# A change to a kernel

A Trainium2 kernel in Tile for eight cores. Each change is traced through the code before it is run; then its result is given, and at the end why.

## The inputs

From the reference program:

~~~python
D_MODEL = 1024
BATCH = 1
SEQ = 1024
DEPTH = 1
N_MIXERS = 2
N_HYENA_LAYERS = (DEPTH + N_MIXERS - 1) // N_MIXERS
N_NA_LAYERS = DEPTH // N_MIXERS
GRID_W = 64
RMS_EPS = 1e-6
HY_SHORT_CONV = 3
HY_EMB_DIM = 33
HY_N_BANDS = (HY_EMB_DIM - 1) // 2
HY_FILTER_WIDTH = 64
HY_FAST_DECAY_PCT = 0.3
HY_SLOW_DECAY_PCT = 1.5
HY_DECAY_TARGET = 1e-2
NA_HEADS = 16
NA_HEAD_DIM = D_MODEL // NA_HEADS
NA_KH = 8
NA_KW = 16
FFN_HIDDEN = -(-8 * D_MODEL // (3 * 256)) * 256
kernel_name = "hybrid_hyena_natten_encoder"
_drawn_inputs = setup_float32
def setup_float32(seed: int = 0) -> dict:
    key = jax.random.key(0)
    ks = iter(jax.random.split(key, 40))
    nrm = lambda shape, scale: scale * jax.random.normal(next(ks), shape, jnp.float32)
    D, F, NH, NN = D_MODEL, FFN_HIDDEN, N_HYENA_LAYERS, N_NA_LAYERS
    base_decay = jnp.abs(jnp.linspace(math.log(HY_DECAY_TARGET) / HY_SLOW_DECAY_PCT,
                                      math.log(HY_DECAY_TARGET) / HY_FAST_DECAY_PCT, D, dtype=jnp.float32))
    return {
        "x": nrm((BATCH, SEQ, D), 1.0),
        "norm_mix": 1.0 + nrm((DEPTH, D), 0.02),
        "norm_ffn": 1.0 + nrm((DEPTH, D), 0.02),
        "norm_final": 1.0 + nrm((D,), 0.02),
        "hy_w_in": nrm((NH, D, 3 * D), D ** -0.5),
        "hy_b_in": nrm((NH, 3 * D), 0.02),
        "hy_conv_w": nrm((NH, HY_SHORT_CONV, 3 * D), HY_SHORT_CONV ** -0.5),
        "hy_conv_b": nrm((NH, 3 * D), 0.02),
        "hy_f_w1": nrm((NH, HY_EMB_DIM, HY_FILTER_WIDTH), HY_EMB_DIM ** -0.5),
        "hy_f_b1": nrm((NH, HY_FILTER_WIDTH), 0.02),
        "hy_f_w2": nrm((NH, HY_FILTER_WIDTH, HY_FILTER_WIDTH), HY_FILTER_WIDTH ** -0.5),
        "hy_f_b2": nrm((NH, HY_FILTER_WIDTH), 0.02),
        "hy_f_w3": nrm((NH, HY_FILTER_WIDTH, HY_FILTER_WIDTH), HY_FILTER_WIDTH ** -0.5),
        "hy_f_b3": nrm((NH, HY_FILTER_WIDTH), 0.02),
        "hy_f_freq": 1.0 + nrm((NH, HY_FILTER_WIDTH), 0.02),
        "hy_f_wout": nrm((NH, HY_FILTER_WIDTH, 2 * D), HY_FILTER_WIDTH ** -0.5),
        "hy_decay": base_decay * (1.0 + nrm((NH, 2, D), 0.05)),
        "hy_skip": nrm((NH, D), 0.5),
        "hy_w_out": nrm((NH, D, D), D ** -0.5),
        "hy_b_out": nrm((NH, D), 0.02),
        "na_w_qkv": nrm((NN, D, 3 * D), D ** -0.5),
        "na_b_qkv": nrm((NN, 3 * D), 0.02),
        "na_rpb": nrm((NN, NA_HEADS, 2 * NA_KH - 1, 2 * NA_KW - 1), 0.02),
        "na_w_o": nrm((NN, D, D), D ** -0.5),
        "na_b_o": nrm((NN, D), 0.02),
        "ffn_w_gate": nrm((DEPTH, D, F), D ** -0.5),
        "ffn_w_up": nrm((DEPTH, D, F), D ** -0.5),
        "ffn_w_down": nrm((DEPTH, F, D), F ** -0.5),
    }
def setup_float32(seed=0):
    import zlib
    import numpy as np
    out = dict(_drawn_inputs(seed))
    spreads = {}
    factors = {'norm_mix': 3.148,
     'norm_ffn': 12.898,
     'norm_final': 8.961,
     'hy_b_in': 3.52,
     'hy_conv_b': 3.364,
     'hy_f_b1': 8.0,
     'hy_f_b2': 8.0,
     'hy_f_b3': 8.0,
     'hy_f_freq': 8.0,
     'hy_decay': 3.354,
     'hy_b_out': 22.552}
    for name, (base, spread) in spreads.items():
        noise = np.random.default_rng([zlib.crc32(name.encode()), seed]).standard_normal(out[name].shape)
        drawn = base * np.exp(spread * noise) if base else spread * noise
        out[name] = __import__('jax').numpy.asarray(drawn.astype(out[name].dtype))
    for name, factor in factors.items():
        out[name] = (out[name] * factor).astype(out[name].dtype)
    return out
def setup_inputs():
    return {k: jnp.asarray(v).astype(jnp.bfloat16) for k, v in setup_float32(0).items()}
~~~

## The kernel

This version passes the check below. Lines that stand in the diff are not repeated here, as marked.

~~~python
import numpy as np
import ml_dtypes
from concourse import mybir
import concourse.bass as bass
from concourse.replica_groups import get_cc_xor_peer_info
BF = mybir.dt.bfloat16
F32 = mybir.dt.float32
ACT = mybir.ActivationFunctionType
ALU = mybir.AluOpType
EPS = 1e-6
ALL = [list(range(8))]
TWO_PI = 6.283185
MAGIC = 12582912.0
C8 = ("core_a", "core_b", "hbm")
NF = 4
# ... lines 16 to 22 stand in the diff
        "ffn_w_up": (None, None, "hbm"),
        "ffn_w_down": (None, "hbm", None),
    }
def _consts():
    bf = ml_dtypes.bfloat16
    n = np.arange(512)[:, None].astype(np.float64)
    j = np.arange(512)[None, :].astype(np.float64)
    th = np.pi * (2 * n + 1) * (4 * j + 1) / 4096.0
    mp = np.cos(th) + np.sin(th)
    mm = np.cos(th) - np.sin(th)
    perm = np.concatenate([np.arange(0, 512, 2), np.arange(1, 512, 2)])
    th1 = np.pi * (perm[:, None] + 1.0) * (4 * j + 1) / 2048.0
    cc, ss = np.cos(th1), np.sin(th1)
    def chunk(m):
        return m.reshape(4, 128, 512).transpose(1, 0, 2)
    fwd = np.stack([chunk(mp), chunk(mm)], axis=1)
    filt = np.stack([chunk(cc), chunk(ss)], axis=1)
    inv = np.stack([chunk(mp.T), chunk(mm.T)], axis=1)
    pos = np.concatenate([perm + 1, 1023 - perm])
    pos[1023] = 0
    L = 1024
    t = np.linspace(0.0, 1.0, L, dtype=np.float32).astype(np.float64)
    w = 2.0 * np.pi * np.arange(L) / L
# ... lines 46 to 67 stand in the diff
    K = _consts()
    dr = {k: nc.inline_tensor(v, name="cst_" + k) for k, v in K.items()}
    out = outs[0]
    class Ordered:
        def __init__(self, eng):
            self.eng = eng
        def __getattr__(self, name):
            f = getattr(self.eng, name)
            return lambda *a, **k: tc.keep_in_program_order(f(*a, **k))
# ... lines 77 to 89 stand in the diff
    def after(inst, *deps):
        for d in deps:
            tc.add_manual_dep(inst.ins, d.ins.name, mybir.DependencyInfo(mybir.DependencyClass.Sync, mybir.DependencyReason.DATA), reason="hold")
    def load(out_, in_, *deps):
        d = nc.sync.dma_start(out=out_, in_=in_)
        tc.keep_in_program_order(d)
# ... lines 96 to 219 stand in the diff
    gu = []
    def load_gu(q, *deps):
        f0, f1 = 256 * q, min(256 * q + 256, 1408)
        t = T([128, 2, 8, f1 - f0], BF, "gu%d" % q)
# ... lines 224 to 232 stand in the diff
    s1 = T([128, 1], F32, "s1")
    vec.tensor_scalar(out=s1[:], in0=colsM[:, 0:1], scalar1=1.0 / (2 * np.pi), scalar2=None, op0=ALU.mult)
# ... lines 235 to 291 stand in the diff
            p = bank("pc%d%d" % (g, hf))
            for k in range(3):
# ... lines 294 to 316 stand in the diff
            mm(ph[:, i, :], lhsT=h3[b0:b0 + 64, 128 * (c % 4):128 * (c % 4) + 128],
               rhs=wout2[b0:b0 + 64].rearrange("p a b -> p (a b)"), start=True, stop=True)
        vec.tensor_tensor(out=hh[:, 2 * q:2 * q + 2, :], in0=ph[:], in1=E[:, 2 * q:2 * q + 2, :], op=ALU.mult)
# ... lines 320 to 333 stand in the diff
    h1 = hh[:, :, 128:256]
    vec.tensor_tensor(out=RC[:, :, 0, :], in0=h0[:, 0:4], in1=h1[:, 0:4], op=ALU.add)
# ... lines 336 to 356 stand in the diff
            mm(psum_s[:], lhsT=ha[:, c, 128 * d:128 * d + 128], rhs=ones[:], start=(c == 0 and d == 0), stop=(c == 7 and d == 1))
    ssum = T([128, 1], F32, "ssum")
    vec.tensor_tensor(out=ssum[:], in0=psum_s[:], in1=h00a[:], op=ALU.add)
# ... lines 360 to 379 stand in the diff
    vec.tensor_copy(out=R1[:, :, 0, :], in_=psP[:])
    act.activation(out=R1[:, :, 1, :], in_=psM[:], func=ACT.Copy, scale=sgE)
    vec.tensor_copy(out=R2[:, :, 0, :], in_=psM[:])
    act.activation(out=R2[:, :, 1, :], in_=psP[:], func=ACT.Copy, scale=sgO)
    GR = T([128, 4, 2, 2, 128], BF, "GR")
    PQ = T([128, 4, 2, 256], BF, "PQ")
    def spectrum(jc):
        js = slice(128 * jc, 128 * jc + 128)
        pg = bank("pg%d" % jc, (128, 2, 2, 128))
        for par in range(2):
            for c in (2 * par, 2 * par + 1):
                mm(pg[:, par], lhsT=filt[:, 0, c, js], rhs=RC[:, c], start=(c == 2 * par), stop=False)
            for c in (2 * par, 2 * par + 1):
                mm(pg[:, par], lhsT=filt[:, 1, c, js], rhs=RS[:, c], start=False, stop=(c == 2 * par + 1))
        od = tmp.tile([128, 2, 128], F32, tag="od", name="od")
        act.copy(out=od[:], in_=pg[:, 1])
        vec.tensor_tensor(out=GR[:, jc, :, 0, :], in0=pg[:, 0], in1=od[:], op=ALU.add)
        vec.tensor_tensor(out=GR[:, jc, 0, 1, :], in0=od[:, 0], in1=pg[:, 0, 0], op=ALU.subtract)
        vec.tensor_tensor(out=GR[:, jc, 1, 1, :], in0=pg[:, 0, 1], in1=od[:, 1], op=ALU.subtract)
    def forward(jc):
        pp = bank("pp%d" % jc, (128, 2, 256))
        for q, R in enumerate((R1, R2)):
            for c in range(4):
                mm(pp[:, q, :], lhsT=fwd[:, q, c, 128 * jc:128 * jc + 128], rhs=R[:, c].rearrange("p a b -> p (a b)"), start=(c == 0), stop=(c == 3))
        act.copy(out=PQ[:, jc], in_=pp[:])
    U = T([128, 4, 3, 128], BF, "U")
    V = T([128, 4, 3, 128], BF, "V")
    def product(hj):
        js = slice(2 * hj, 2 * hj + 2)
        P, Q = PQ[:, js, 0, :], PQ[:, js, 1, :]
        Gr = GR[:, js, 0].rearrange("p j a b -> p j (a b)")
        Gn = GR[:, js, 1].rearrange("p j a b -> p j (a b)")
        t1 = tmp.tile([128, 2, 256], BF, tag="t1", name="t1")
        t2 = tmp.tile([128, 2, 256], BF, tag="t2", name="t2")
        vec.tensor_tensor(out=t1[:], in0=P, in1=Gr, op=ALU.mult)
        vec.tensor_tensor(out=t2[:], in0=Q, in1=Gn, op=ALU.mult)
        vec.tensor_tensor(out=U[:, js, 0:2, :], in0=t1[:].rearrange("p j (a b) -> p j a b", a=2), in1=t2[:].rearrange("p j (a b) -> p j a b", a=2), op=ALU.add)
        t3 = tmp.tile([128, 2, 256], BF, tag="t1", name="t3")
        t4 = tmp.tile([128, 2, 256], BF, tag="t2", name="t4")
        vec.tensor_tensor(out=t3[:], in0=Q, in1=Gr, op=ALU.mult)
        vec.tensor_tensor(out=t4[:], in0=P, in1=Gn, op=ALU.mult)
        vec.tensor_tensor(out=V[:, js, 0:2, :], in0=t3[:].rearrange("p j (a b) -> p j a b", a=2), in1=t4[:].rearrange("p j (a b) -> p j a b", a=2), op=ALU.subtract)
        vec.tensor_scalar(out=V[:, js, 2, :], in0=V[:, js, 1, :], scalar1=-1.0, scalar2=None, op0=ALU.mult)
        vec.tensor_scalar(out=U[:, js, 2, :], in0=U[:, js, 1, :], scalar1=-1.0, scalar2=None, op0=ALU.mult)
    for jc in range(4):
        spectrum(jc)
    forward(0)
    forward(1)
    product(0)
# ... lines 429 to 439 stand in the diff
        mm(p[:], lhsT=Dk[:], rhs=s[:, 0:512], start=True, stop=False)
        mm(p[:], lhsT=D[:], rhs=s[:, 512:1024], start=False, stop=False)
    def inv_m(jc):
        mm(ym[:], lhsT=V[:, jc, 0, :], rhs=inv[:, 1, jc, :], start=False, stop=False)
        mm(ym[:, 0::2], lhsT=U[:, jc, 1, :], rhs=inv[:, 0, jc, 0::2], start=False, stop=False)
        mm(ym[:, 1::2], lhsT=U[:, jc, 2, :], rhs=inv[:, 0, jc, 1::2], start=False, stop=(jc == 3))
    def inv_p(jc):
        mm(yp[:], lhsT=U[:, jc, 0, :], rhs=inv[:, 0, jc, :], start=False, stop=False)
        mm(yp[:, 0::2], lhsT=V[:, jc, 2, :], rhs=inv[:, 1, jc, 0::2], start=False, stop=False)
        mm(yp[:, 1::2], lhsT=V[:, jc, 1, :], rhs=inv[:, 1, jc, 1::2], start=False, stop=(jc == 3))
    for f, jc in ((inv_m, 0), (inv_m, 1), (inv_p, 0), (inv_p, 1), (inv_m, 2), (inv_m, 3), (inv_p, 2), (inv_p, 3)):
# ... lines 451 to 461 stand in the diff
        def pair_send(dst, src, sem):
            for arm in tc.SwitchCoreId([mybir.EngineType.Pool], n=128):
                i = get_cc_xor_peer_info(arm.logical, 1, node_id_4=arm.node_id_4)
                cc.remote_dma(dst, src, remote_sem=sem, pid=i.peer_pid, routing_id=i.peer_routing_id, dma_engine_mask=i.peer_dma_mask)
# ... lines 466 to 472 stand in the diff
        pms = bank("pms", (128, 1))
        for dc in range(8):
# ... lines 475 to 481 stand in the diff
        rbc = T([128, 128], F32, "rbc")
        def gate_up_mm(hc, rhs, n):
            w = gu[hc // 2]
            i = hc % 2
            pf = bank("pf", (128, 2, n))
            for m in range(2):
                for k in range(8):
                    mm(pf[:, m, :], lhsT=w[:, m, k, 128 * i:128 * i + 128], rhs=rhs(k), start=(k == 0), stop=(k == 7))
            return pf
        def gate_up_ev(pf, n, rb, dst):
            g_, u_ = pf[:, 0, :], pf[:, 1, :]
            if rb:
                gt = tmp.tile([128, 2, 128], F32, tag="gt", name="gt")
                vec.tensor_tensor(out=gt[:], in0=pf[:], in1=rbc[:].unsqueeze(1).broadcast_to([128, 2, 128]), op=ALU.mult)
                g_, u_ = gt[:, 0, :], gt[:, 1, :]
            sl = tmp.tile([128, 256], BF, tag="sl", name="sl")
            act.activation(out=sl[:, 0:n], in_=g_, func=ACT.Silu)
            vec.tensor_tensor(out=dst, in0=u_, in1=sl[:, 0:n], op=ALU.mult)
        own = lambda k: x1g[:, k, :]
        pf0 = gate_up_mm(0, own, 128)
        for dc in range(8):
            mm(pms[:], lhsT=sqT[:, dc, :], rhs=ones[:], start=(dc == 0), stop=(dc == 7))
        ms2 = T([128, 1], F32, "ms2")
# ... lines 505 to 515 stand in the diff
        pair_send(h2X[:, 1], h2X[:, 0], cc.sems[1])
        for q in range(3, 6):
            load_gu(q, h2i)
        wd = [T([128, n, 1024], BF, "wd%d" % i) for i, n in enumerate((4, 4, 3))]
        for i, n in enumerate((4, 4, 3)):
            load(wd[i][:], wdv[:, 4 * i:4 * i + n], h2i)
        gate_up_ev(pf0, 128, True, aT[:, 0, 0, :])
        gate_up_ev(pf1, 128, True, aT[:, 1, 0, :])
        for hc in range(2, NF):
            gate_up_ev(gate_up_mm(hc, own, 128), 128, True, aT[:, hc, 0, :])
        for hc in range(NF, 11):
            gate_up_ev(gate_up_mm(hc, lambda k: h2X[:, :, k, :], 256), 256, False, aT[:, hc].rearrange("p a b -> p (a b)"))
        for hc in range(NF):
            gate_up_ev(gate_up_mm(hc, lambda k: h2X[:, 1, k, :], 128), 128, False, aT[:, hc, 1, :])
        prs = T([128, 8, 128], BF, "prs")
        xr = T([128, 8, 128], F32, "xr")
        order = list(range(NF, 11)) + list(range(NF))
        def down(dst, dc, side, t0, t1):
            for n, hc in enumerate(order):
                mm(dst, lhsT=wd[hc // 4][:, hc % 4, 128 * dc:128 * dc + 128], rhs=aT[:, hc, side, t0:t1], start=(n == 0), stop=(n == 10))
        for i in range(2):
            cs = slice(4 * i, 4 * i + 4)
            pd = bank("pd%d" % i, (128, 4, 128))
            for d in range(4):
                down(pd[:, d, :], 4 * i + d, 1, 0, 128)
            act.copy(out=prs[:, cs], in_=pd[:])
            pair_send(prr[:, cs], prs[:, cs], cc.sems[2 + i])
        for i in range(2):
            cs = slice(4 * i, 4 * i + 4)
            vec.tensor_tensor(out=xr[:, cs], in0=x1T[:, cs], in1=prr[:, cs], op=ALU.add)
        x2T = T([128, 8, 128], F32, "x2T")
        x2g = T([128, 8, 128], BF, "x2g")
        sq3 = T([128, 8, 128], BF, "sq3")
        of = T([64, 2, 1024], BF, "of")
        ov = out[0].rearrange("(r t) d -> t r d", t=128)
        po = {}
        def rows_mm(t, i):
            t0, t1 = SETS[t]
            p = po[t, i] = bank("po%d%d" % (t, i), (128, 4, t1 - t0))
            for d in range(4):
                down(p[:, d, :], 4 * i + d, 0, t0, t1)
        def rows_ev(t, i):
            t0, t1 = SETS[t]
            cs = slice(4 * i, 4 * i + 4)
            vec.tensor_tensor(out=x2T[:, cs, t0:t1], in0=po[t, i][:], in1=xr[:, cs, t0:t1], op=ALU.add)
            act.activation(out=sq3[:, cs, t0:t1], in_=x2T[:, cs, t0:t1], func=ACT.Square, scale=1.0 / 32.0)
            vec.tensor_tensor(out=x2g[:, cs, t0:t1], in0=x2T[:, cs, t0:t1], in1=gfc[:, cs].unsqueeze(2).broadcast_to([128, 4, t1 - t0]), op=ALU.mult)
        def rows_out(t):
            t0, t1 = SETS[t]
            n = t1 - t0
            pm3 = bank("pm3%d" % t, (n, 1))
            for dc in range(8):
                mm(pm3[:], lhsT=sq3[:, dc, t0:t1], rhs=ones[:], start=(dc == 0), stop=(dc == 7))
            ms3 = T([n, 1], F32, "ms3%d" % t)
            vec.tensor_scalar(out=ms3[:], in0=pm3[:], scalar1=EPS, scalar2=None, op0=ALU.add)
            rs3 = T([n, 1], F32, "rs3%d" % t)
            pool.tensor_tensor(out=rs3[:], in0=ms3[:], in1=neg_half[0:n], op=ALU.pow)
            o = of[0:n, t, :]
# ... lines 574 to 580 stand in the diff
                else:
                    act.activation(out=o[:, 512:1024], in_=src, func=ACT.Copy, scale=rs3[:])
            for arm in tc.SwitchCoreId([mybir.EngineType.Pool], n=128):
                rank = arm.logical % 8
                if rank:
                    p = get_cc_xor_peer_info(arm.logical, rank, node_id_4=arm.node_id_4)
                    cc.remote_dma(oall[rank // 4][t0:t1, rank % 4, :], o, remote_sem=cc.sems[4 + 2 * t + rank // 4], pid=p.peer_pid, routing_id=p.peer_routing_id, dma_engine_mask=p.peer_dma_mask)
                else:
                    cc.wait_inc(cc.sems[4 + 2 * t], 48, acquire=[oall[0][t0:t1]])
                    cc.wait_inc(cc.sems[5 + 2 * t], 32, acquire=[oall[1][t0:t1]])
            load(ov[t0:t1, 0, :], o)
            load(ov[t0:t1, 1:4, :], oall[0][t0:t1, 1:4])
            load(ov[t0:t1, 4:8, :], oall[1][t0:t1])
        rows_mm(0, 0)
        rows_ev(0, 0)
        rows_mm(0, 1)
        rows_ev(0, 1)
        rows_mm(1, 0)
        rows_out(0)
        rows_ev(1, 0)
# ... lines 601 to 606 stand in the diff
~~~

## The check

Each version is built for the chip and then run in the instruction-level simulator with its race detector on. The run must end, and the outputs must be finite and agree with the reference within bounds. A version can fail by a data race, a semaphore race, a deadlock, NaN or inf, wrong values, a read of memory that it has not written, or a refusal by the build. The simulator fills memory that was never written with NaN and refuses most reads of bytes that still belong to an earlier tile. Tile gives a tile its slot at its first write; tiles of one tag take their slots in the order in which the code first writes them, while other ready work may be reordered; a deadlock over slots is found when the kernel is built.

## Change 1, to the kernel above

~~~diff
--- before.py
+++ after.py
@@ -16,7 +16,6 @@
 SETS = ((0, 64), (64, 128))
 def input_shard_spec():
     return {
-        "x": (None, C8, None),
         "hy_decay": (None, None, C8),
         "hy_skip": (None, C8),
         "ffn_w_gate": (None, None, "hbm"),
@@ -46,22 +45,21 @@
     bands = np.linspace(1e-4, 15, 16)
     feat = np.concatenate([t[:, None], np.cos(bands[None] * w[:, None]), -np.sin(bands[None] * w[:, None])], axis=1)
     feat = feat[pos].T
-    ft = np.zeros((112, 512), np.float32)
-    ft[0:33] = feat[:, 0:512]
-    ft[64:97] = feat[:, 512:1024]
-    c16 = np.zeros((128, 16), np.float32)
+    c0 = np.zeros((128, 592), np.float32)
+    c0[0:33, 0:512] = feat[:, 0:512]
+    c0[64:97, 0:512] = feat[:, 512:1024]
+    c16 = c0[:, 512:528]
     c16[:, 0:8] = -t[pos].reshape(8, 128).T
     p = np.arange(128)
     c16[:, 8] = np.where(p % 2 == 0, 1.0, -1.0)
     c16[:, 9] = -c16[:, 8]
     c16[:, 10] = -0.5
+    c0[:, 528:592] = np.eye(128).astype(bf).view(np.float32)
     return dict(
         fwd=np.ascontiguousarray(fwd).astype(bf),
         filt=np.ascontiguousarray(filt).astype(bf),
         inv=np.ascontiguousarray(inv).astype(bf),
-        feat=ft,
-        c16=c16,
-        ident=np.eye(128).astype(bf),
+        c0=c0,
     )
 def kernel(tc, ins, outs):
     nc = tc.nc
@@ -77,13 +75,20 @@
     vec, act, pool, pe = Ordered(nc.vector), Ordered(nc.scalar), Ordered(nc.gpsimd), Ordered(nc.tensor)
     sb = tc.alloc_tile_pool(name="sb", bufs=1)
     tmp = tc.alloc_tile_pool(name="tmp", bufs=2)
-    ps = tc.alloc_tile_pool(name="ps", bufs=8, space=bass.MemoryType.PSUM)
-    def bank(name, shape=(128, 512), dt=F32):
-        return ps.tile(list(shape), dt, tag="b", name=name)
+    psA = tc.alloc_tile_pool(name="psA", bufs=4, space=bass.MemoryType.PSUM)
+    psB = tc.alloc_tile_pool(name="psB", bufs=4, space=bass.MemoryType.PSUM)
+    turn = [0]
+    def bank(name, shape=(128, 512), dt=F32, pool=None):
+        if pool is None:
+            turn[0] += 1
+            pool = (psA, psB)[turn[0] % 2]
+        return pool.tile(list(shape), dt, tag="b", name=name)
+    def bankB(name, shape=(128, 512), dt=F32):
+        return bank(name, shape, dt, psB)
     share = {
-        "y1": "hh", "x1T": "hh", "xr": "ha", "h2X": "E", "aT": "win", "prr": "h", "prs": "hT", "PQ": "muk", "GR": "hm01",
-        "x2T": "hm01", "of": "muk", "x2g": "R1", "sq3": "R2", "x1g": "v", "sqT": "sq", "em": "feat",
-        "wd0": "filt", "wd1": "fwd", "oall0": "ev0", "oall1": "ev1",
+        "y1": "hh", "x1T": "hh", "xr": "ha", "h2X": "E", "aT": "win", "prr": "sq0", "prs": "sq1", "PQ": "muk", "GR": "hm01",
+        "x2T": "hm01", "of": "muk", "x2g": "R1", "sq3": "R2", "x1g": "v", "sqT": "sq2", "sq3t": "s", "sq4": "v", "sq5": "x0g", "sq6": "R1", "sq7": "R2",
+        "wd0": "filt", "wd1": "fwd", "oall0": "xT0", "oall1": "xT1",
     }
     def T(shape, dt, name):
         return sb.tile(list(shape), dt, name=name, tag=share.get(name, name))
@@ -96,124 +101,104 @@
         after(d, *deps)
         return d
     mm, tr = pe.matmul, pe.transpose
+    act.preload_act_table(ACT.Exp)
+    xT = [T([128, 4, 1024], BF, "xT%d" % i) for i in range(2)]
+    xv = ins["x"][0]
+    for i in range(4):
+        tc.keep_in_program_order(nc.sync.dma_start_transpose(out=xT[i // 2][:, 2 * (i % 2):2 * (i % 2) + 2, :], in_=xv[:, 256 * i:256 * i + 256]))
+    xc = lambda c: xT[c // 4][:, c % 4, :]
+    dec = T([128, 2, 128], BF, "dec")
+    act.dma_start(out=dec[:], in_=ins["hy_decay"][0:1].broadcast_to([128, 2, 128]))
+    c0 = T([128, 592], F32, "c0")
+    act.dma_start(out=c0[:], in_=dr["c0"][:, :])
+    pida = nc.scalar.partition_id()
+    cha = bass.ds(pida * 128, 128)
+    win = T([128, 8, 3, 128], BF, "win")
+    wv = ins["hy_w_in"][0].rearrange("(k p) (g c) -> p k g c", p=128, g=3)
+    for g in (2, 1):
+        act.dma_start(out=win[:, :, g, :], in_=wv[:, :, g, cha])
+    wout2 = T([128, 2, 128], BF, "wout2")
+    for h in range(2):
+        act.dma_start(out=wout2[64 * h:64 * h + 64], in_=ins["hy_f_wout"][0].rearrange("w (d c) -> w d c", d=2)[:, :, cha])
+    feat = c0[0:112, 0:512]
+    c16 = c0[:, 512:528]
+    ident = c0[:, 528:592].bitcast(BF)
+    sgE = c16[:, 8:9]
+    sgO = c16[:, 9:10]
+    neg_half = c16[:, 10:11]
+    w1d = T([112, 64], BF, "w1d")
+    w2d = T([128, 64], BF, "w2d")
+    w3d = T([128, 64], BF, "w3d")
+    rowsM = T([4, 128], BF, "rowsM")
+    rowsG = T([8, 128], BF, "rowsG")
+    rowsB = T([16, 128], BF, "rowsB")
+    rowsL = T([24, 128], BF, "rowsL")
+    vec.memset(w1d[:], 0.0)
     warm = T([128, 512], BF, "warm")
     vec.memset(warm[:], 1.0)
     def busy(n):
-        pb = bank("pb")
+        pb = bankB("pb")
         for _ in range(n):
             mm(pb[:], lhsT=warm[:, 0:128], rhs=warm[:], start=True, stop=True)
-    act.preload_act_table(ACT.Exp)
-    xt = T([128, 1024], BF, "xt")
-    load(xt[:], ins["x"][0])
-    rowsM = T([4, 128], BF, "rowsM")
+    def rowm(i, k):
+        pool.dma_start(out=rowsM[i:i + 1, :].rearrange("p (h c) -> p h c", h=2), in_=ins[k][0:1, :].unsqueeze(1).broadcast_to([1, 2, 64]))
+    for h in range(2):
+        pool.dma_start(out=w1d[64 * h:64 * h + 33, :], in_=ins["hy_f_w1"][0])
     for i, k in enumerate(("hy_f_freq", "hy_f_b1", "hy_f_b2", "hy_f_b3")):
-        load(rowsM[i:i + 1, :].rearrange("p (h c) -> p h c", h=2), ins[k][0:1, :].unsqueeze(1).broadcast_to([1, 2, 64]))
-    dec = T([128, 2, 128], BF, "dec")
-    act.dma_start(out=dec[:], in_=ins["hy_decay"][0:1].broadcast_to([128, 2, 128]))
-    c16 = T([128, 16], F32, "c16")
-    act.dma_start(out=c16[:], in_=dr["c16"][:, :])
-    ident = T([128, 128], BF, "ident")
-    act.dma_start(out=ident[:], in_=dr["ident"][:, :])
-    rowsG = T([8, 128], BF, "rowsG")
-    act.dma_start(out=rowsG[:], in_=ins["norm_mix"].rearrange("o (c p) -> (o c) p", p=128))
-    feat = T([112, 512], F32, "feat")
-    act.dma_start(out=feat[:], in_=dr["feat"][:, :])
+        rowm(i, k)
+    pool.dma_start(out=rowsG[:], in_=ins["norm_mix"].rearrange("o (c p) -> (o c) p", p=128))
+    for wd_, k in ((w2d, "hy_f_w2"), (w3d, "hy_f_w3")):
+        for h in range(2):
+            pool.dma_start(out=wd_[64 * h:64 * h + 64, :], in_=ins[k][0])
     pid = nc.sync.partition_id()
     ch = bass.ds(pid * 128, 128)
-    win = T([128, 8, 3, 128], BF, "win")
-    wv = ins["hy_w_in"][0].rearrange("(k p) (g c) -> p k g c", p=128, g=3)
-    for g in (2, 1, 0):
-        load(win[:, :, g, :], wv[:, :, g, ch])
-    rowsB = T([16, 128], BF, "rowsB")
+    load(win[:, :, 0, :], wv[:, :, 0, ch])
     load(rowsB[0:9, :], ins["hy_conv_w"].rearrange("o k (g c) -> (o k g) c", g=3)[:, ch])
     load(rowsB[9:12, :], ins["hy_b_in"].rearrange("o (g c) -> (o g) c", g=3)[:, ch])
     load(rowsB[12:15, :], ins["hy_conv_b"].rearrange("o (g c) -> (o g) c", g=3)[:, ch])
     load(rowsB[15:16, :], ins["hy_skip"][:, :])
-    wout2 = T([128, 2, 128], BF, "wout2")
-    for h in range(2):
-        load(wout2[64 * h:64 * h + 64], ins["hy_f_wout"][0].rearrange("w (d c) -> w d c", d=2)[:, :, ch])
-    w1d = T([112, 64], BF, "w1d")
-    w2d = T([128, 64], BF, "w2d")
-    w3d = T([128, 64], BF, "w3d")
-    rowsL = T([24, 128], BF, "rowsL")
-    vec.memset(w1d[:], 0.0)
-    for h in range(2):
-        pool.dma_start(out=w1d[64 * h:64 * h + 33, :], in_=ins["hy_f_w1"][0])
-    def late_rows():
-        for wd_, k in ((w2d, "hy_f_w2"), (w3d, "hy_f_w3")):
-            for h in range(2):
-                pool.dma_start(out=wd_[64 * h:64 * h + 64, :], in_=ins[k][0])
-    def later_rows():
-        pool.dma_start(out=rowsL[0:8, :], in_=ins["norm_ffn"].rearrange("o (c p) -> (o c) p", p=128))
-        pool.dma_start(out=rowsL[8:16, :], in_=ins["norm_final"].rearrange("(c p) -> c p", p=128))
-        pool.dma_start(out=rowsL[16:24, :], in_=ins["hy_b_out"].rearrange("o (c p) -> (o c) p", p=128))
-    sgE = c16[:, 8:9]
-    sgO = c16[:, 9:10]
-    neg_half = c16[:, 10:11]
     mask2 = T([128, 128], BF, "mask2")
     vec.memset(mask2[:], 0.0)
     vec.memset(mask2[0:64, 0:64], 1.0)
     vec.memset(mask2[64:128, 64:128], 1.0)
     ones = T([128, 1], BF, "ones")
     vec.memset(ones[:], 1.0)
-    ones32 = T([128, 128], F32, "ones32")
-    vec.memset(ones32[:], 1.0)
-    zt = [T([128, 1026], BF, "zt%d" % i) for i in range(2)]
-    for z in zt:
-        vec.memset(z[:, 0:1], 0.0)
-        vec.memset(z[:, 1025:1026], 0.0)
+    zero8 = T([128, 8], BF, "zero8")
+    vec.memset(zero8[:], 0.0)
+    busy(8)
     dabs = T([128, 256], F32, "dabs")
     dec2 = dec[:].rearrange("p a b -> p (a b)")
     vec.scalar_tensor_tensor(out=dabs[:], in0=dec2, scalar=-1.0, in1=dec2, op0=ALU.mult, op1=ALU.max)
-    sq = T([128, 1024], BF, "sq")
-    ms1 = T([128, 2], F32, "ms1")
-    act.activation(out=sq[:, 0:576], in_=xt[:, 0:576], func=ACT.Square, scale=1.0 / 32.0, accum_out=ms1[:, 0:1])
-    vec.scalar_tensor_tensor(out=sq[:, 576:1024], in0=xt[:, 576:1024], scalar=1.0 / 1024.0, in1=xt[:, 576:1024], op0=ALU.mult, op1=ALU.mult, accum_out=ms1[:, 1:2])
-    vec.scalar_tensor_tensor(out=ms1[:, 0:1], in0=ms1[:, 0:1], scalar=EPS, in1=ms1[:, 1:2], op0=ALU.add, op1=ALU.add)
-    rs1 = T([128, 1], F32, "rs1")
-    pool.tensor_tensor(out=rs1[:], in0=ms1[:, 0:1], in1=neg_half, op=ALU.pow)
-    late_rows()
     E = T([128, 8, 256], BF, "E")
     for c in range(8):
         act.activation(out=E[:, c], in_=dabs[:], func=ACT.Exp, scale=c16[:, c:c + 1])
     act.preload_act_table(ACT.Silu)
-    prG = bank("prG", (128, 8), BF)
-    tr(prG[:], rowsG[:], ident[0:8, 0:8])
-    g1c = T([128, 8], F32, "g1c")
-    vec.tensor_copy(out=g1c[:], in_=prG[:])
-    h = T([128, 1024], BF, "h")
-    vec.tensor_scalar(out=h[:], in0=xt[:], scalar1=rs1[:], scalar2=None, op0=ALU.mult)
-    pt = [bank("pt%d" % i, (128, 4, 128), BF) for i in range(2)]
-    for c in range(8):
-        tr(pt[c // 4][:, c % 4, :], h[:, 128 * c:128 * c + 128], ident[:])
-    hT = T([128, 8, 128], BF, "hT")
+    sq = [T([128, 1024], BF, "sq3t" if c == 3 else "sq%d" % c) for c in range(8)]
+    def square(c):
+        if c in (0, 3, 6):
+            vec.tensor_tensor(out=sq[c][:], in0=xc(c), in1=xc(c), op=ALU.mult)
+        elif c in (1, 4):
+            pool.tensor_tensor(out=sq[c][:], in0=xc(c), in1=xc(c), op=ALU.mult)
+        else:
+            act.activation(out=sq[c][:], in_=xc(c), func=ACT.Square)
+    identN = T([128, 128], BF, "identN")
+    pool.tensor_scalar(out=identN[:], in0=ident, scalar1=-1.0, scalar2=None, op0=ALU.mult)
+    filt = T([128, 2, 4, 512], BF, "filt")
+    load(filt[:], dr["filt"][:, :, :, :])
+    load(rowsL[0:8, :], ins["norm_ffn"].rearrange("o (c p) -> (o c) p", p=128))
+    load(rowsL[8:16, :], ins["norm_final"].rearrange("(c p) -> c p", p=128))
+    load(rowsL[16:24, :], ins["hy_b_out"].rearrange("o (c p) -> (o c) p", p=128))
+    xO = T([128, 8, 128], BF, "xO")
     for i in range(2):
-        cs = slice(4 * i, 4 * i + 4)
-        vec.tensor_tensor(out=hT[:, cs], in0=pt[i][:], in1=g1c[:, cs].unsqueeze(2).broadcast_to([128, 4, 128]), op=ALU.mult)
-    ev = [T([128, 8, 4, 128], BF, "ev%d" % i) for i in range(2)]
-    flag = T([128, 1], F32, "flag")
-    with tc.collective(replica_groups=ALL, shared_outs=[ev[0][:], ev[1][:]], sems=2) as cc:
-        for i in range(2):
-            inc = cc.remote_dma_broadcast_einops(ev[i][:], hT[:, 4 * i:4 * i + 4, :], remote_sem=cc.sems[i], repeat="R p c f -> S p R c f")
-            tc.keep_in_program_order(cc.last_trigger)
-            if i == 1:
-                sent = pool.memset(flag[:], 0.0)
-                later_rows()
-            cc.wait_inc(cc.sems[i], inc, acquire=[ev[i][:]])
-    identN = T([128, 128], BF, "identN")
-    pool.tensor_scalar(out=identN[:], in0=ident[:], scalar1=-1.0, scalar2=None, op0=ALU.mult)
-    ident32 = T([128, 128], F32, "ident32")
-    pool.tensor_copy(out=ident32[:], in_=ident[:])
-    filt = T([128, 2, 4, 512], BF, "filt")
-    load(filt[:], dr["filt"][:, :, :, :], sent)
+        load(xO[:, 4 * i:4 * i + 4, :], xT[i][:, :, ch])
     fwd = T([128, 2, 4, 512], BF, "fwd")
-    load(fwd[:], dr["fwd"][:, :, :, :], sent)
+    load(fwd[:], dr["fwd"][:, :, :, :])
     inv = T([128, 2, 4, 512], BF, "inv")
-    load(inv[:], dr["inv"][:, :, :, :], sent)
+    load(inv[:], dr["inv"][:, :, :, :])
     wo = T([128, 8, 1024], BF, "wo")
     wov = ins["hy_w_out"][0].rearrange("(k p) d -> p k d", p=128)
     for i in range(2):
-        load(wo[:, 4 * i:4 * i + 4], wov[:, 4 * i:4 * i + 4], sent)
+        load(wo[:, 4 * i:4 * i + 4], wov[:, 4 * i:4 * i + 4])
     wgv = ins["ffn_w_gate"][0].rearrange("(k p) f -> p k f", p=128)
     wuv = ins["ffn_w_up"][0].rearrange("(k p) f -> p k f", p=128)
     wdv = ins["ffn_w_down"][0].rearrange("(k p) d -> p k d", p=128)
@@ -224,9 +209,10 @@
         load(t[:, 0], wgv[:, :, f0:f1], *deps)
         load(t[:, 1], wuv[:, :, f0:f1], *deps)
         gu.append(t)
-    load_gu(0, sent)
-    load_gu(1, sent)
-    prM = bank("prM", (128, 4), BF)
+    load_gu(0)
+    load_gu(1)
+    load_gu(2)
+    prM = bankB("prM", (128, 4), BF)
     tr(prM[:], rowsM[:], ident[0:4, 0:4])
     colsM = T([128, 4], F32, "colsM")
     vec.tensor_copy(out=colsM[:], in_=prM[:])
@@ -235,57 +221,49 @@
     s2 = T([128, 3], F32, "s2")
     vec.tensor_scalar(out=s2[:], in0=colsM[:, 1:4], scalar1=s1[:], scalar2=None, op0=ALU.mult)
     wf = []
-    for i, (w, p) in enumerate(((w1d, 112), (w2d, 128), (w3d, 128))):
-        t = T([p, 2, 64], F32, "wf%d" % i)
+    def wfold(w, p):
+        t = T([p, 2, 64], F32, "wf%d" % len(wf))
         vec.tensor_tensor(out=t[:], in0=w[:].unsqueeze(1).broadcast_to([p, 2, 64]), in1=mask2[0:p].rearrange("p (a b) -> p a b", a=2), op=ALU.mult)
         wf.append(t)
-    cur = feat
     muk = T([128, 2, 512], F32, "muk")
     hm01 = T([128, 2, 512], F32, "hm01")
     h3 = T([128, 512], BF, "h3")
     hin = lambda l, c: feat[:, c] if l == 0 else hm01[:, l - 1, c]
-    def mlp(l):
+    pm = {}
+    def mlp_mm(l):
         for i in range(2):
             c = slice(256 * i, 256 * i + 256)
-            pm = bank("pm%d%d" % (l, i), (128, 256))
-            mm(pm[:], lhsT=wf[l][:].rearrange("p a b -> p (a b)"), rhs=hin(l, c), start=True, stop=True)
+            pm[i] = bankB("pm%d%d" % (l, i), (128, 256))
+            mm(pm[i][:], lhsT=wf[l][:].rearrange("p a b -> p (a b)"), rhs=hin(l, c), start=True, stop=True)
+    def mlp_act(l):
+        for i in range(2):
+            c = slice(256 * i, 256 * i + 256)
             u, k = muk[:, 0, c], muk[:, 1, c]
-            vec.tensor_scalar(out=u, in0=pm[:], scalar1=s1[:], scalar2=s2[:, l:l + 1], op0=ALU.mult, op1=ALU.add)
+            vec.tensor_scalar(out=u, in0=pm[i][:], scalar1=s1[:], scalar2=s2[:, l:l + 1], op0=ALU.mult, op1=ALU.add)
             vec.tensor_scalar(out=k, in0=u, scalar1=MAGIC, scalar2=MAGIC, op0=ALU.add, op1=ALU.subtract)
             vec.tensor_tensor(out=u, in0=u, in1=k, op=ALU.subtract)
             act.activation(out=hm01[:, l, c] if l < 2 else h3[:, c], in_=u, func=ACT.Sin, scale=TWO_PI)
-    mlp(0)
-    busy(2)
-    mlp(1)
-    prB = bank("prB", (128, 16), BF)
-    tr(prB[:], rowsB[:], ident[0:16, 0:16])
-    colsB = T([128, 16], F32, "colsB")
-    vec.tensor_copy(out=colsB[:], in_=prB[:])
-    dg = {}
-    for g in (2, 1, 0):
-        for k in range(3):
-            dg[g, k] = T([128, 128], BF, "dg%d%d" % (g, k))
-            pool.tensor_scalar(out=dg[g, k][:], in0=ident[:], scalar1=colsB[:, 3 * k + g:3 * k + g + 1], scalar2=None, op0=ALU.mult)
-    pxT = bank("pxT", (128, 8, 128), BF)
-    for c in range(8):
-        tr(pxT[:, c, :], xt[:, 128 * c:128 * c + 128], ident[:])
-    xT = T([128, 8, 128], BF, "xT")
-    act.copy(out=xT[:], in_=pxT[:])
     pz = {}
-    def inproj(g, i):
+    def inproj(g, c0_, c1_):
         for hf in range(2):
-            if i == 0:
-                pz[g, hf] = bank("pz%d%d" % (g, hf))
-            for c in range(4):
-                kc = 4 * i + c
-                mm(pz[g, hf][:], lhsT=win[:, kc, g, :], rhs=ev[i][:, 4 * hf:4 * hf + 4, c, :], start=(kc == 0), stop=(kc == 7))
-    def evict_z(g, z, eng):
+            if c0_ == 0:
+                pz[g, hf] = bank("pz%d%d" % (g, hf), pool=psA if g else psB)
+            for c in range(c0_, c1_):
+                mm(pz[g, hf][:], lhsT=win[:, c, g, :], rhs=xc(c)[:, 512 * hf:512 * hf + 512], start=(c == 0), stop=(c == 7))
+    g1c = T([128, 8], BF, "g1c")
+    def gain(g, eng):
+        eng.tensor_tensor(out=win[:, :, g, :], in0=win[:, :, g, :], in1=g1c[:].unsqueeze(2).broadcast_to([128, 8, 128]), op=ALU.mult)
+    ms1 = T([128, 2, 8], F32, "ms1")
+    def stats(i):
+        pst = bankB("pst%d" % i, (128, 8))
+        mm(pst[:], lhsT=warm[:, 0:128], rhs=zero8[:], start=True, stop=False)
+        for c in range(4 * i, 4 * i + 4):
+            for b in range(8):
+                mm(pst[:, b:b + 1], lhsT=sq[c][:, 128 * b:128 * b + 128], rhs=ones[:], start=False, stop=(c == 4 * i + 3 and b == 7))
+        return pst
+    def evict_z(g, z):
         for hf in range(2):
-            o = z[:, 1 + 512 * hf:513 + 512 * hf]
-            if eng[hf] == "a":
-                act.activation(out=o, in_=pz[g, hf][:], func=ACT.Identity, bias=colsB[:, 9 + g:10 + g])
-            else:
-                vec.tensor_scalar(out=o, in0=pz[g, hf][:], scalar1=colsB[:, 9 + g:10 + g], scalar2=None, op0=ALU.add)
+            vec.tensor_tensor(out=z[:, 1 + 512 * hf:513 + 512 * hf], in0=pz[g, hf][:], in1=rbc1[:, 512 * hf:512 * hf + 512], op=ALU.mult)
     def conv(g, z):
         pc = []
         for hf in range(2):
@@ -294,23 +272,62 @@
                 mm(p[:], lhsT=dg[g, k][:], rhs=z[:, 512 * hf + k:512 * hf + k + 512], start=(k == 0), stop=(k == 2))
             pc.append(p)
         return pc
-    busy(4)
-    inproj(2, 0)
-    mlp(2)
-    inproj(1, 0)
-    prL = bank("prL", (128, 24), BF)
-    tr(prL[:], rowsL[:], ident[0:24, 0:24])
-    colsL = T([128, 24], F32, "colsL")
-    vec.tensor_copy(out=colsL[:], in_=prL[:])
-    g2c, gfc, boc = colsL[:, 0:8], colsL[:, 8:16], colsL[:, 16:24]
-    p00 = bank("p00", (128, 1))
+    wfold(w1d, 112)
+    mlp_mm(0)
+    square(0)
+    square(1)
+    prG = bankB("prG", (128, 8), BF)
+    tr(prG[:], rowsG[:], ident[0:8, 0:8])
+    vec.tensor_copy(out=g1c[:], in_=prG[:])
+    gain(2, vec)
+    inproj(2, 0, 2)
+    mlp_act(0)
+    gain(1, vec)
+    wfold(w2d, 128)
+    inproj(1, 0, 2)
+    mlp_mm(1)
+    square(2)
+    mlp_act(1)
+    square(3)
+    wfold(w3d, 128)
+    inproj(2, 2, 4)
+    inproj(1, 2, 4)
+    mlp_mm(2)
+    gain(0, pool)
+    square(4)
+    square(5)
+    mlp_act(2)
+    square(6)
+    pst = stats(0)
+    vec.tensor_scalar(out=ms1[:, 0], in0=pst[:], scalar1=1.0 / 1024.0, scalar2=EPS, op0=ALU.mult, op1=ALU.add)
+    inproj(2, 4, 6)
+    inproj(1, 4, 6)
+    square(7)
+    prB = bankB("prB", (128, 16), BF)
+    tr(prB[:], rowsB[:], ident[0:16, 0:16])
+    colsB = T([128, 16], F32, "colsB")
+    vec.tensor_copy(out=colsB[:], in_=prB[:])
+    zt = [T([128, 1026], BF, "zt%d" % i) for i in range(3)]
+    for g in range(3):
+        vec.tensor_scalar(out=zt[g][:, 0:1026:1025], in0=colsB[:, 9 + g:10 + g].broadcast_to([128, 2]), scalar1=-1.0, scalar2=None, op0=ALU.mult)
+    cbias = T([128, 3], F32, "cbias")
+    vec.tensor_tensor(out=cbias[:], in0=colsB[:, 0:3], in1=colsB[:, 3:6], op=ALU.add)
+    vec.tensor_tensor(out=cbias[:], in0=cbias[:], in1=colsB[:, 6:9], op=ALU.add)
+    vec.tensor_tensor(out=cbias[:], in0=cbias[:], in1=colsB[:, 9:12], op=ALU.mult)
+    vec.tensor_tensor(out=cbias[:], in0=cbias[:], in1=colsB[:, 12:15], op=ALU.add)
+    dg = {}
+    for g in (2, 1):
+        for k in range(3):
+            dg[g, k] = T([128, 128], BF, "dg%d%d" % (g, k))
+            pool.tensor_scalar(out=dg[g, k][:], in0=ident, scalar1=colsB[:, 3 * k + g:3 * k + g + 1], scalar2=None, op0=ALU.mult)
+    p00 = bankB("p00", (128, 1))
     mm(p00[:], lhsT=wout2[64:128, 0, :], rhs=h3[64:128, 511:512], start=True, stop=True)
     h00 = T([128, 1], F32, "h00")
     vec.tensor_copy(out=h00[:], in_=p00[:])
     vec.memset(h3[64:128, 511:512], 0.0)
     hh = T([128, 8, 256], BF, "hh")
     for q in range(4):
-        ph = bank("ph%d" % q, (128, 2, 256))
+        ph = bankB("ph%d" % q, (128, 2, 256))
         for i in range(2):
             c = 2 * q + i
             b0 = 64 * (c // 4)
@@ -320,14 +337,33 @@
     v = T([128, 1024], BF, "v")
     s = T([128, 1024], BF, "s")
     x0g = T([128, 1024], BF, "x0g")
-    inproj(2, 1)
-    evict_z(2, zt[0], "aa")
+    inproj(2, 6, 8)
+    inproj(1, 6, 8)
+    pst = stats(1)
+    vec.scalar_tensor_tensor(out=ms1[:, 1], in0=pst[:], scalar=1.0 / 1024.0, in1=ms1[:, 0], op0=ALU.mult, op1=ALU.add)
+    rs1 = T([128, 8], F32, "rs1")
+    pool.tensor_tensor(out=rs1[:], in0=ms1[:, 1], in1=neg_half.broadcast_to([128, 8]), op=ALU.pow)
+    rs1h = T([128, 8], BF, "rs1h")
+    vec.tensor_copy(out=rs1h[:], in_=rs1[:])
     ha = T([128, 8, 256], BF, "ha")
     act.activation(out=ha[:], in_=hh[:], func=ACT.Abs)
     h00a = T([128, 1], F32, "h00a")
     act.activation(out=h00a[:], in_=h00[:], func=ACT.Abs)
-    inproj(1, 1)
-    evict_z(1, zt[1], "dd")
+    prL = bankB("prL", (128, 24), BF)
+    tr(prL[:], rowsL[:], ident[0:24, 0:24])
+    colsL = T([128, 24], F32, "colsL")
+    vec.tensor_copy(out=colsL[:], in_=prL[:])
+    g2c, gfc, boc = colsL[:, 0:8], colsL[:, 8:16], colsL[:, 16:24]
+    inproj(0, 0, 4)
+    rbc1 = T([128, 1024], F32, "rbc1")
+    for hf in range(2):
+        prb1 = bankB("prb1%d" % hf, (128, 4, 128))
+        for b in range(4):
+            mm(prb1[:, b, :], lhsT=rs1h[:, 4 * hf + b:4 * hf + b + 1].broadcast_to([128, 128]), rhs=ident, start=True, stop=True)
+        act.copy(out=rbc1[:, 512 * hf:512 * hf + 512], in_=prb1[:].rearrange("p a b -> p (a b)"))
+    inproj(0, 4, 8)
+    evict_z(2, zt[2])
+    evict_z(1, zt[1])
     RC = T([128, 4, 2, 128], BF, "RC")
     RS = T([128, 4, 2, 128], BF, "RS")
     h0 = hh[:, :, 0:128]
@@ -336,21 +372,24 @@
     pool.tensor_tensor(out=RS[:, :, 1, :], in0=h0[:, 0:4], in1=h1[:, 0:4], op=ALU.subtract)
     pool.tensor_tensor(out=RS[:, :, 0, :], in0=h0[:, 4:8], in1=h1[:, 4:8], op=ALU.add)
     vec.tensor_tensor(out=RC[:, :, 1, :], in0=h0[:, 4:8], in1=h1[:, 4:8], op=ALU.subtract)
-    pc = conv(2, zt[0])
+    pc = conv(2, zt[2])
     for hf in range(2):
-        act.activation(out=v[:, 512 * hf:512 * hf + 512], in_=pc[hf][:], func=ACT.Identity, bias=colsB[:, 14:15])
+        act.activation(out=v[:, 512 * hf:512 * hf + 512], in_=pc[hf][:], func=ACT.Identity, bias=cbias[:, 2:3])
     pc = conv(1, zt[1])
-    vec.scalar_tensor_tensor(out=s[:, 0:512], in0=pc[0][:], scalar=colsB[:, 13:14], in1=v[:, 0:512], op0=ALU.add, op1=ALU.mult)
-    vec.scalar_tensor_tensor(out=s[:, 1023:511:-1], in0=pc[1][:], scalar=colsB[:, 13:14], in1=v[:, 512:1024], op0=ALU.add, op1=ALU.mult)
-    for i in range(2):
-        inproj(0, i)
-    evict_z(0, zt[0], "aa")
+    vec.scalar_tensor_tensor(out=s[:, 0:512], in0=pc[0][:], scalar=cbias[:, 1:2], in1=v[:, 0:512], op0=ALU.add, op1=ALU.mult)
+    vec.scalar_tensor_tensor(out=s[:, 1023:511:-1], in0=pc[1][:], scalar=cbias[:, 1:2], in1=v[:, 512:1024], op0=ALU.add, op1=ALU.mult)
+    evict_z(0, zt[0])
+    y1 = T([128, 1024], F32, "y1")
+    pool.tensor_scalar(out=y1[:], in0=zt[0][:, 1:1025], scalar1=colsB[:, 3:4], scalar2=cbias[:, 0:1], op0=ALU.mult, op1=ALU.add)
+    pool.scalar_tensor_tensor(out=y1[:], in0=zt[0][:, 0:1024], scalar=colsB[:, 0:1], in1=y1[:], op0=ALU.mult, op1=ALU.add)
+    pool.scalar_tensor_tensor(out=x0g[:, 0:512], in0=zt[0][:, 2:514], scalar=colsB[:, 6:7], in1=y1[:, 0:512], op0=ALU.mult, op1=ALU.add)
+    pool.scalar_tensor_tensor(out=x0g[:, 1023:511:-1], in0=zt[0][:, 514:1026], scalar=colsB[:, 6:7], in1=y1[:, 512:1024], op0=ALU.mult, op1=ALU.add)
     yrecv = T([128, 8, 128], BF, "yrecv")
     h2X = T([128, 2, 8, 128], BF, "h2X")
     prr = T([128, 8, 128], BF, "prr")
     oall = [T([128, 4, 1024], BF, "oall%d" % i) for i in range(2)]
     for o in oall:
-        pool.memset(o[:], 0.0)
+        pool.memset(o[:].rearrange("p a b -> p (a b)").bitcast(F32), 0.0)
     psum_s = bank("ps_s", (128, 1))
     for c in range(8):
         for d in range(2):
@@ -360,20 +399,17 @@
     ginv = T([128, 1], F32, "ginv")
     vec.reciprocal(out=ginv[:], in_=ssum[:])
     vec.tensor_scalar(out=ginv[:], in0=ginv[:], scalar1=1.0 / 2048.0, scalar2=None, op0=ALU.mult)
-    gw = T([128, 4], F32, "gw")
-    for i, c in enumerate((0, 3, 6, 12)):
-        vec.tensor_tensor(out=gw[:, i:i + 1], in0=ginv[:], in1=colsB[:, c:c + 1], op=ALU.mult)
     dcol = T([128, 1], F32, "dcol")
     vec.scalar_tensor_tensor(out=dcol[:], in0=colsB[:, 15:16], scalar=ssum[:], in1=h00[:], op0=ALU.mult, op1=ALU.add)
     Dk = T([128, 128], BF, "Dk")
-    pool.tensor_scalar(out=Dk[:], in0=ident[:], scalar1=dcol[:], scalar2=1024.0, op0=ALU.mult, op1=ALU.mult)
+    pool.tensor_scalar(out=Dk[:], in0=ident, scalar1=dcol[:], scalar2=1024.0, op0=ALU.mult, op1=ALU.mult)
     Dn = T([128, 128], BF, "Dn")
-    pool.tensor_scalar(out=Dn[:], in0=ident[:], scalar1=dcol[:], scalar2=-1024.0, op0=ALU.mult, op1=ALU.mult)
+    pool.tensor_scalar(out=Dn[:], in0=ident, scalar1=dcol[:], scalar2=-1024.0, op0=ALU.mult, op1=ALU.mult)
     psP = bank("psP", (128, 4, 128))
     psM = bank("psM", (128, 4, 128))
     for p, idn in ((psP, ident), (psM, identN)):
         for c in range(4):
-            mm(p[:, c, :], lhsT=s[:, 128 * c:128 * c + 128], rhs=ident[:], start=True, stop=False)
+            mm(p[:, c, :], lhsT=s[:, 128 * c:128 * c + 128], rhs=ident, start=True, stop=False)
             mm(p[:, c, :], lhsT=s[:, 512 + 128 * c:640 + 128 * c], rhs=idn[:], start=False, stop=True)
     R1 = T([128, 4, 2, 128], BF, "R1")
     R2 = T([128, 4, 2, 128], BF, "R2")
@@ -429,11 +465,6 @@
     forward(2)
     forward(3)
     product(1)
-    y1 = T([128, 1024], F32, "y1")
-    act.activation(out=y1[:], in_=zt[0][:, 1:1025], func=ACT.Identity, scale=gw[:, 1:2], bias=gw[:, 3:4])
-    vec.scalar_tensor_tensor(out=y1[:], in0=zt[0][:, 0:1024], scalar=gw[:, 0:1], in1=y1[:], op0=ALU.mult, op1=ALU.add)
-    vec.scalar_tensor_tensor(out=x0g[:, 0:512], in0=zt[0][:, 2:514], scalar=gw[:, 2:3], in1=y1[:, 0:512], op0=ALU.mult, op1=ALU.add)
-    vec.scalar_tensor_tensor(out=x0g[:, 1023:511:-1], in0=zt[0][:, 514:1026], scalar=gw[:, 2:3], in1=y1[:, 512:1024], op0=ALU.mult, op1=ALU.add)
     yp = bank("yp")
     ym = bank("ym")
     for p, D in ((ym, Dn), (yp, Dk)):
@@ -451,11 +482,11 @@
         f(jc)
     busy(7)
     em = T([128, 512], F32, "em")
-    act.copy(out=em[:], in_=ym[:])
+    act.activation(out=em[:], in_=ym[:], func=ACT.Copy, scale=ginv[:])
     ysend = T([128, 1024], BF, "ysend")
     yt = T([128, 1024], BF, "yt")
-    vec.tensor_tensor(out=yt[:, 0:512], in0=yp[:], in1=em[:], op=ALU.add)
-    vec.tensor_tensor(out=yt[:, 512:1024], in0=yp[:], in1=em[:], op=ALU.subtract)
+    vec.scalar_tensor_tensor(out=yt[:, 0:512], in0=yp[:], scalar=ginv[:], in1=em[:], op0=ALU.mult, op1=ALU.add)
+    vec.scalar_tensor_tensor(out=yt[:, 512:1024], in0=yp[:], scalar=ginv[:], in1=em[:], op0=ALU.mult, op1=ALU.subtract)
     vec.tensor_tensor(out=ysend[:, 0:512], in0=yt[:, 0:512], in1=x0g[:, 0:512], op=ALU.mult)
     ysi = vec.tensor_tensor(out=ysend[:, 1023:511:-1], in0=yt[:, 512:1024], in1=x0g[:, 512:1024], op=ALU.mult)
     with tc.collective(replica_groups=ALL, shared_outs=[yrecv[:], h2X[:], prr[:], oall[0][:], oall[1][:]], sems=8, alternate_barrier_sems=True) as cc:
@@ -466,7 +497,6 @@
             cc.wait_inc(sem, 16, acquire=[dst])
         inc = cc.remote_dma_broadcast_einops(yrecv[:], ysend[:].rearrange("p (s f) -> p s f", s=8), remote_sem=cc.sems[0], rearrange="R p S f -> S p R f")
         cc.wait_inc(cc.sems[0], inc, acquire=[yrecv[:]])
-        load_gu(2, ysi)
         x1T = T([128, 8, 128], F32, "x1T")
         x1g = T([128, 8, 128], BF, "x1g")
         sqT = T([128, 8, 128], BF, "sqT")
@@ -475,7 +505,7 @@
             pw = bank("pw%d" % dc, (128, 128))
             for r in range(8):
                 mm(pw[:], lhsT=wo[:, r, 128 * dc:128 * dc + 128], rhs=yrecv[:, r, :], start=(r == 0), stop=(r == 7))
-            vec.scalar_tensor_tensor(out=x1T[:, dc, :], in0=pw[:], scalar=boc[:, dc:dc + 1], in1=xT[:, dc, :], op0=ALU.add, op1=ALU.add)
+            vec.scalar_tensor_tensor(out=x1T[:, dc, :], in0=pw[:], scalar=boc[:, dc:dc + 1], in1=xO[:, dc, :], op0=ALU.add, op1=ALU.add)
             vec.tensor_scalar(out=x1g[:, dc, :], in0=x1T[:, dc, :], scalar1=g2c[:, dc:dc + 1], scalar2=None, op0=ALU.mult)
             act.activation(out=sqT[:, dc, :], in_=x1T[:, dc, :], func=ACT.Square, scale=1.0 / 32.0)
         aT = T([128, 11, 2, 128], BF, "aT")
@@ -505,11 +535,11 @@
         vec.tensor_scalar(out=ms2[:], in0=pms[:], scalar1=EPS, scalar2=None, op0=ALU.add)
         rs2 = T([128, 1], F32, "rs2")
         pool.tensor_tensor(out=rs2[:], in0=ms2[:], in1=neg_half, op=ALU.pow)
-        dgr = T([128, 128], F32, "dgr")
-        vec.tensor_scalar(out=dgr[:], in0=ident32[:], scalar1=rs2[:], scalar2=None, op0=ALU.mult)
+        rs2h = T([128, 1], BF, "rs2h")
+        vec.tensor_copy(out=rs2h[:], in_=rs2[:])
         pf1 = gate_up_mm(1, own, 128)
         prb = bank("prb", (128, 128))
-        mm(prb[:], lhsT=ones32[:], rhs=dgr[:], start=True, stop=True)
+        mm(prb[:], lhsT=rs2h[:].broadcast_to([128, 128]), rhs=ident, start=True, stop=True)
         act.copy(out=rbc[:], in_=prb[:])
         for i in range(2):
             h2i = vec.tensor_tensor(out=h2X[:, 0, 4 * i:4 * i + 4, :], in0=x1g[:, 4 * i:4 * i + 4, :], in1=rbc[:].unsqueeze(1).broadcast_to([128, 4, 128]), op=ALU.mult)
@@ -574,7 +604,7 @@
             for i in range(2):
                 pt3 = bank("pt3%d%d" % (t, i), (n, 4, 128), BF)
                 for d in range(4):
-                    tr(pt3[:, d, :], x2g[:, 4 * i + d, t0:t1], ident[:])
+                    tr(pt3[:, d, :], x2g[:, 4 * i + d, t0:t1], ident)
                 src = pt3[:].rearrange("p a b -> p (a b)")
                 if i == 0:
                     vec.tensor_scalar(out=o[:, 0:512], in0=src, scalar1=rs3[:], scalar2=None, op0=ALU.mult)
@@ -601,6 +631,7 @@
         rows_mm(1, 1)
         rows_ev(1, 1)
         rows_out(1)
-    ps.release()
+    psB.release()
+    psA.release()
     tmp.release()
     sb.release()
~~~

### Trace

**Step 1, the hunks.**
- Spec: `x` is whole on each core.
- `_consts`: feat, c16 and the identity are packed into `c0` [128, 592] float32.
- Pools: eight banks become `psA` and `psB`, four each, with a `turn` counter. `share` is rewritten (sq0 to sq7, prr, prs, sqT, oall0 on xT0, oall1 on xT1), and `em` gets its own tag.
- Prologue: four DMA transposes fill xT0 and xT1, loads move to the ACT and Pool queues, the first collective goes, and `xO` arrives.
- `load_gu(2)` moves up; `sent` and `load_gu(2, ysi)` go.
- Norm: squares, `stats`, `rs1h`, `rbc1`; the gain is folded into `win`.
- The biases move to `cbias`, with zt edges at -b. The third conv moves to Pool.
- `gw` goes and `ginv` moves to `em` and `yt`. `x1T` reads `xO`; `prb` uses `rs2h`; `ident` becomes an AP.

**Step 2, packed constants.** Does `c16 = c0[:, 512:528]` reach `c0`? It is a numpy view, so its writes land there. The 128x128 bf16 identity viewed as float32 is 128x64, exactly columns 528:592. `.bitcast(BF)` restores [128,128]. Rows 33:64 and 97:112 of feat are zero, and `vec.memset(w1d[:], 0.0)` covers the same rows of w1d before the Pool DMAs. No NaN enters the K=112 matmul.

**Step 3, transposes.** `xv[:, 256*i:256*i+256]` is [1024,256] bf16 from DRAM to SBUF [128,2,1024]. The trips i=0,1 fill xT[0] chunks 0:2 and 2:4, and i=2,3 fill xT[1]. All four are on the SP queue, so there is one transposing stream. The Trainium skill's page "DMA: Bandwidth & Descriptors" asks for HWDGE, a 2-byte dtype, partitions a multiple of 16 and an SBUF destination; each holds. Exact argument shapes of the builder call remain unseen.

**Step 4, own tokens.** `load(xO[:, 4*i:4*i+4, :], xT[i][:, :, ch])` takes tokens 128*pid onward. yrecv on core S holds token slice S (`R p S f -> S p R f`), and `ch` already matches the C8 shards in channel slicing. The addition in `x1T` is aligned.

**Step 5, norm statistics.** `pst` is opened by warm x zero8 with start=True, which writes 0 in all 8 columns. Then c=0,b=0 adds to column 0, c=1,b=4 to column 4, and c=3,b=7 ends. No second start clears the bits. ms1[:,0] = sum/1024 + EPS, and the second half adds sum/1024. The power gives rs1[p,b] for token 128b+p. In `prb1`, out[m,n] = sum_k rs1h[k]*I[k,n] = rs1h[n], placed at 512hf+128b+n: the right token. Each of the four starts in the bank is a finished group, so clearing its bits loses nothing. Bf16 rounding of rs1 is about 0.2 to 0.4 percent, the size of the rounding `h` already had.

**Step 6, gain and bias.** g1c[p,c] is norm_mix[128c+p], and win[p,k,g,·] is multiplied by g1c[p,k]. inproj(2,0,2) follows gain(2), inproj(1) follows gain(1), and inproj(0) follows gain(0, pool). Is the missing bias recovered? With z' = z - b, the conv loses b(w0+w1+w2). cbias[g] = (colsB[g]+colsB[3+g]+colsB[6+g])*colsB[9+g]+colsB[12+g] restores it. True padding 0 becomes -b, written at columns 0 and 1025 by `0:1026:1025`. Channels g=2 and g=1 use cbias 2:3 and 1:2. The Pool path uses colsB 3 for the middle tap, 0 for the left and 6 for the right, matching 3k+g with g=0.

**Step 7, ginv.** The old factor sat in x0g. Now em = ym*ginv and yt = yp*ginv ± em, then times x0g. That is the same product, and ginv is written before.

**Step 8, tags.** s: sq3t, then s. v: sq4, v, x1g. x0g: sq5, x0g. R1: sq6, R1, x2g. R2: sq7, R2, sq3. The last reader of any square is stats(1), issued before every successor. `sq[3]` takes the name "sq3t", so it does not meet the later "sq3". y1 now starts earlier on hh; the hh readers (ha, RC, RS) all stand above it, and the RS ones precede it on Pool too. The oall memsets wait for xT's readers, among them inproj(0,4,8) and the xO loads, which sit on SP behind loads that wait on nothing later. No cycle.

**Step 9, banks.** psA: pz20, pz21, pz10, pz11 fill all four. psB, in order: pb, prM, pm00, pm01, prG, pm10, pm11, pm20, pm21, pst0, prB, p00, ph0..3, pst1, prL, pz00, pz01, prb10, prb11. Each reuse waits on an earlier evacuation or, for pb, which nobody reads, on its own matmuls. With pz00 and pz01 held, prb10 and prb11 take the other two and act.copy frees them. Then pc20 (B, turn 1), pc21 (A, turn 2), pc10 (B), pc11 (A). The A tiles need evict_z(2), which needs rbc1 and full pz2, all issued earlier on PE. psum_s (B, turn 5) waits for pc20's reader or evict_z(0), and neither depends on it. Later psP A, psM B, pg alternate, yp A, ym B, pb in B beside ym. pms is turn 18 in A, with pw alternating, pf0 B, pf1 A, prb B: at most three live in a pool.

**Step 10, in-order queues.** stats(0) on PE needs sq0..3, whose producers on Vector, Pool and ACT wait for xT and for work issued earlier, such as loads, the gains and the MLP. It closes.

**Step 11, space.** Main tiles: xT 16384, c0 2368, win 6144, E 4096, sq0-2 6144, five shared 10240, filt/fwd/inv 24576, xO 2048, wo 16384, gu 45056, muk/hm01/h3 9216, hh/ha 8192, zt 6156, rbc1 4096, RC/RS 4096, U/V 6144, em/ysend/yt 6144, wd2 6144, tmp 9216, others about 12 KiB. Near 205,000 bytes, against about 212,800 usable: roughly 8 KB spare.

**Step 12, operand rules.** Pool touches only SBUF, zt, y1, win, ident and xT among it. The broadcast lhsT has column step 0, inside the -1,023 to 1,024 range the Trainium skill's TensorE page gives for fast weight load. On Pool `scalar_tensor_tensor` is new; the Trainium skill does not say it is refused. `act.activation` with Copy and an AP scale is already used by R1.

**Step 13, removed collective.** Its waits went with ev, hT and sent; no printed line still names them. The remaining collective opens with its own shared_outs, and prr's slot (sq0) and oall's (xT) are the same on all cores. How its entry barrier is formed is left to the builder.

**Step 14, weighing.** No fault was followed to a failure. The riskiest new access is oall on xT's slots, closed by the memset's wait on xT's readers. Left over are builder refusals of the Pool op, the transpose shape or the register-offset SBUF source. The forecast is a pass.

Verdict before the run: it passes the check (chance of passing: 77 in 100).

### Result

The version was refused by the build.

~~~text
ValueError: I-520: Engine Pool is invalid for TensorScalarPtr instruction. Must be DVE. A scalar_tensor_tensor runs only on the Vector engine (DVE), and the compiler refuses the program. Use nc.vector.scalar_tensor_tensor
~~~

## Trying a fix

Step 12 is where the trace met this fault and waved it through: it called `scalar_tensor_tensor` on Pool new, but not refused. I-520 refuses exactly that form, as TensorScalarPtr on Pool. The third conv's three such lines, two taps into `x0g` and one into `y1`, need the Vector engine; its `tensor_scalar` can stay.

~~~diff
--- before.py
+++ after.py
@@ -382,7 +382,7 @@
     y1 = T([128, 1024], F32, "y1")
     pool.tensor_scalar(out=y1[:], in0=zt[0][:, 1:1025], scalar1=colsB[:, 3:4], scalar2=cbias[:, 0:1], op0=ALU.mult, op1=ALU.add)
-    pool.scalar_tensor_tensor(out=y1[:], in0=zt[0][:, 0:1024], scalar=colsB[:, 0:1], in1=y1[:], op0=ALU.mult, op1=ALU.add)
-    pool.scalar_tensor_tensor(out=x0g[:, 0:512], in0=zt[0][:, 2:514], scalar=colsB[:, 6:7], in1=y1[:, 0:512], op0=ALU.mult, op1=ALU.add)
-    pool.scalar_tensor_tensor(out=x0g[:, 1023:511:-1], in0=zt[0][:, 514:1026], scalar=colsB[:, 6:7], in1=y1[:, 512:1024], op0=ALU.mult, op1=ALU.add)
+    vec.scalar_tensor_tensor(out=y1[:], in0=zt[0][:, 0:1024], scalar=colsB[:, 0:1], in1=y1[:], op0=ALU.mult, op1=ALU.add)
+    vec.scalar_tensor_tensor(out=x0g[:, 0:512], in0=zt[0][:, 2:514], scalar=colsB[:, 6:7], in1=y1[:, 0:512], op0=ALU.mult, op1=ALU.add)
+    vec.scalar_tensor_tensor(out=x0g[:, 1023:511:-1], in0=zt[0][:, 514:1026], scalar=colsB[:, 6:7], in1=y1[:, 512:1024], op0=ALU.mult, op1=ALU.add)
     yrecv = T([128, 8, 128], BF, "yrecv")
     h2X = T([128, 2, 8, 128], BF, "h2X")
~~~

No printed Pool line uses the refused form any more, and the arithmetic, tiles and space are unchanged. Vector now waits for Pool's first write of `y1`, which needs `evict_z(0)` and the readers of `hh`. All of these are issued earlier and need nothing later from Vector, so no cycle forms. What remains is what the refusal may have hidden: the transpose shape, slot waits in `psB`, or the space total. A pass is more likely than not. Chance of passing: 76 in 100.

The patched version passed the check.

The pass confirms that the three calls were the fault and that nothing hidden behind the refusal fails the check; the patched version was not run on a chip. The patch cures the fault and keeps the Pool `tensor_scalar` and the order of the taps, but gives up part of the third conv's move to Pool. The phrase "two taps into `x0g`" above is wrong: both calls apply the right tap, `colsB[:, 6:7]`, one to each half.

## Why change 1 failed

The rule that decides the case comes from the build's message: a `scalar_tensor_tensor` runs only on the Vector engine. `pool` is `Ordered(nc.gpsimd)`, which passes the method through, so the wrapper picks no other engine. Before the change the same three operations, into `y1` and both halves of `x0g`, were issued on `vec`, and that kept them legal. Operands in SBUF do not lift the rule.

On a chip. The build refuses this version, so no program exists and nothing reaches a chip.

The trace in hindsight. Step 12 said "On Pool `scalar_tensor_tensor` is new" and went on without asking for evidence that the builder accepts the pair. Step 14 then listed "builder refusals of the Pool op" only as a leftover and forecast a pass, naming `oall` on `xT`'s slots as the riskiest new access.

The printed code gave a warning, though not a proof. Every printed `scalar_tensor_tensor` in the version before the change is issued on `vec`, while Pool's printed arithmetic there is `tensor_tensor` and `tensor_scalar`. The patched version keeps the `tensor_scalar` that starts `y1` on Pool, with two [128,1] scalars, and passes.

Step 8 has a smaller slip: "The last reader of any square is stats(1)" holds for the squares of chunks 4 to 7. For chunks 0 to 3 it is `stats(0)`, which comes earlier, so the conclusion there stands.

To carry over. When a change moves an instruction to another engine, check that engine and operation as a pair. A `scalar_tensor_tensor` on `nc.gpsimd` is refused by the build even with every operand in SBUF, while `tensor_scalar` with a [128,1] scalar is accepted there.
